# A change to a kernel

A Trainium2 kernel in raw Bass. Each change is traced through the code before it is run; then its result is given, and at the end why.

## The inputs

From the reference program:

~~~python
D_MODEL = 2048
BATCH = 1
SEQ = 256
DEPTH = 1
ATTN_HEADS = 8
HEAD_DIM = 128
ATTN_WIDTH = ATTN_HEADS * HEAD_DIM
CONV_WIDTH = D_MODEL // 2
CONV_K = 3
MOBA_BLOCK = 256
MOBA_TOP_K = 3
QUERY_CHUNK = 64
D_FF = 4 * D_MODEL
PLE_DIM = 256
RMS_EPS = 1e-6
IN_SIZES = (ATTN_WIDTH, ATTN_WIDTH, ATTN_WIDTH, CONV_WIDTH, CONV_WIDTH, CONV_WIDTH, D_MODEL, D_MODEL)
IN_COLS = sum(IN_SIZES)
N_MIXERS = 2
N_META = 16
CONV_WIDTH_2 = 31
HEAD_DIM_2 = 64
N_HEADS = D_MODEL // HEAD_DIM_2
N_KV_HEADS = N_HEADS // 8
GROUP = N_HEADS // N_KV_HEADS
WINDOW = 128
BLOCK = 128
N_BUCKETS = 32
MAX_DISTANCE = 128
D_FF_2 = ((8 * D_MODEL + 3 * 256 - 1) // (3 * 256)) * 256
QKV_WIDTH = (N_HEADS + 2 * N_KV_HEADS) * HEAD_DIM_2
LN_EPS = 1e-5
NEG_INF = -1e30
_drawn_inputs = setup_inputs
def setup_inputs(seed=0):
    out = dict(first_inputs(seed))
    for name, value in second_inputs(seed + 1).items():
        if name != "x":
            out[name + "_2"] = value
    return out
def setup_inputs(seed=0):
    import zlib
    import numpy as np
    out = dict(_drawn_inputs(seed))
    spreads = {}
    factors = {'g_q': 8.0,
     'g_k': 8.0,
     'g_ple': 8.0,
     'conv_b_in_2': 4.461,
     'conv_b_dw_2': 2.784,
     'conv_ln_g_2': 4.317,
     'conv_ln_b_2': 4.998,
     'conv_b_out_2': 3.063,
     'norm_mix_pre_2': 4.579,
     'norm_mix_post_2': 5.173,
     'norm_ffn_pre_2': 4.368,
     'norm_ffn_post_2': 6.367}
    for name, (base, spread) in spreads.items():
        noise = np.random.default_rng([zlib.crc32(name.encode()), seed]).standard_normal(out[name].shape)
        drawn = base * np.exp(spread * noise) if base else spread * noise
        out[name] = jnp.asarray(drawn.astype(out[name].dtype))
    for name, factor in factors.items():
        out[name] = (out[name] * factor).astype(out[name].dtype)
    return out
~~~

## The kernel

This version passes the check below. Parts that the changes do not touch are left out, as marked.

~~~python
from contextlib import ExitStack
import concourse.bass as bass
from concourse import mybir
F32 = mybir.dt.float32
F32R = mybir.dt.float32r
ALU = mybir.AluOpType
ACT = mybir.ActivationFunctionType
AX_X = mybir.AxisListType.X
ds = bass.ds
P = 128
D = 2048
T = 256
KT = D // P
# ... lines 14 to 16 left out
FF1 = 4 * D
PLE = 256
META = 16
TM = T + META
# ... lines 21 to 24 left out
NEG = -1e30
RING = 4
UNIT = 1024
HPW = 256
# ... lines 29 to 35 stand in the diff
CENTRE_TILES = 4
FIRST_CENTRED = 14
OUT_POOL = ((0, 0), (1, 0), (2, 1))
OUT_DVE = ((2, 0), (3, 0), (3, 1), (0, 1), (1, 1))
TURNED = ((0, 0), (1, 0), (2, 0), (3, 0), (2, 1), (3, 1), (0, 1), (1, 1))
XSLOTS = 4
def plan():
# ... lines 43 to 46 left out
    sizes += [("gate", 8, 4), ("conv2", 16, 4), ("out2", 8, 4)]
    for r, pairs in enumerate((8, 8, 6)):
        sizes += [(f"glu{r}", 2 * pairs, 4), (f"back{r}", 8, pairs // 2)]
    at, hp, unit = {}, 0, 0
    for name, n, per in sizes:
        at[name] = (hp, unit)
# ... lines 53 to 55 left out
def two_block_kernel(nc, io, out):
    at, _, UNITS = plan()
    with ExitStack() as ctx:
        def sb(name, shape, dt=F32, where=ctx):
            return where.enter_context(nc.sbuf_tensor(name, shape, dt))
        def sem(name):
            return ctx.enter_context(nc.semaphore(name))
        r = sb("r", [P, KT, T])
        A = sb("A", [P, KT, 2 * TM], F32R)
        B = sb("B", [P, KT, 2 * T], F32R)
# ... lines 66 to 72 left out
        acc = sb("acc", [P, 2 * T])
        var = sb("var", [P, 2 * T])
        root = sb("root", [P, 2 * T])
        rstd = sb("rstd", [P, TM])
# ... lines 77 to 80 left out
        taps2 = sb("taps2", [P, KT, TAPS2])
# ... lines 82 to 84 left out
            S = sb("S", [P, 3 * P], F32, early)
# ... lines 86 to 91 left out
        gp = ctx.enter_context(nc.psum_tensor("gp", [P, 4, 512], F32))
        xp = ctx.enter_context(nc.psum_tensor("xp", [P, 4, 512], F32))
        ones = ones_r[:].bitcast(F32)
# ... lines 95 to 120 left out
        cin2 = area(0, KT, LEN2)
        V = area(KT * LEN2, KT, T)
        U = area(KT * LEN2 + KT * T, KT, T)
        F = area(0, KT, T)
        diag_at = KT * LEN2 + KT * T
        diag_last = area(diag_at, PE_LAST, P)
        centre, minus_centre = var[:, T:2 * T], xp[:, 1, 0:T]
# ... lines 128 to 130 left out
        rt = work[:, KT * T:KT * T + 2 * D].rearrange("p (a d) -> p a d", a=2)
        ot = work[:, KT * T + 2 * D:KT * T + 4 * D].rearrange("p (a d) -> p a d", a=2)
        table_ahead = work[:, 12800:12803]
        post_rstd = xp[:, 1, 0:T]
        first_r = [gp[:, 2, 0:T], gp[:, 3, 0:T]]
# ... lines 136 to 141 left out
        def by_token(bank):
            return xp[:, bank, T:T + 8].rearrange("p (a t) -> p a t", t=2)
        vec = {}
        for row, name in enumerate(["g_mix", "g_mlp", "g_ple"]):
            vec[name] = (0, 16 * row)
        vec["b_in"], vec["b_dw"], vec["ln_g"], vec["ln_b"] = (0, 48), (0, 80), (0, 96), (0, 112)
# ... lines 148 to 153 stand in the diff
            return sum(DVE_END - first_tap(k) for k in range(i))
        def col(name, i):
            half, c = vec[name]
            return gv[:, half, ds(c + i, 1)]
        loaded = [sem(f"loaded{i}") for i in range(RING)]
        hi_ready, lo_ready, unit_used = sem("hi_ready"), sem("lo_ready"), sem("unit_used")
        cross_out, evacuated = sem("cross_out"), sem("evacuated")
        x_loaded = [sem(f"x_loaded{i}") for i in range(4)]
        v_loaded, late_loaded, gain_loaded = sem("v_loaded"), sem("late_loaded"), sem("gain_loaded")
        consts, consts0 = sem("consts"), sem("consts0")
# ... lines 164 to 170 stand in the diff
        r_updated, r_hi, r_ready = sem("r_updated"), sem("r_hi"), sem("r_ready")
        qk_sq, qk_sum, qk_var, qk_ln, qk_root = sem("qk_sq"), sem("qk_sum"), sem("qk_var"), sem("qk_ln"), sem("qk_root")
        qk_newton, qk_rstd, qk_hat, vh_ready = sem("qk_newton"), sem("qk_rstd"), sem("qk_hat"), sem("vh_ready")
        scored, masked, maxed, neg_max, expd = sem("scored"), sem("masked"), sem("maxed"), sem("neg_max"), sem("expd")
# ... lines 175 to 188 left out
        c2_normed, c2_sig, c2_pad = sem("c2_normed"), sem("c2_sig"), sem("c2_pad")
        tap_done, v_ready, last_halves = sem("tap_done"), sem("v_ready"), sem("last_halves")
        diag_ready, diag_last_ready, pe_tapped = sem("diag_ready"), sem("diag_last_ready"), sem("pe_tapped")
        seeded = sem("seeded")
        first_added, centre_sum, centre_ready, bias_ready = (sem("first_added"), sem("centre_sum"), sem("centre_ready"),
                                                             sem("bias_ready"))
# ... lines 195 to 215 left out
        W = {n: tiles(io[n]) for n in ("w_in", "w_attn_out", "w_conv_out", "w_o", "w_up", "w_down", "w_ple_gate",
# ... lines 217 to 220 left out
        def _(sp):
            def load(n, slot, src, first=False):
                if not first:
                    sp.wait_ge(lo_ready, n - RING + 1)
                dst = stage[:, slot, :].rearrange("p (k n) -> p k n", k=src.shape[1])
                sp.dma_start(dst, src).then_inc(loaded[slot], 16)
# ... lines 227 to 244 left out
            win = W["w_in"]
            xv = io["x"].rearrange("b (a p) d -> p (b a) d", p=P)
            for c in range(4):
                sp.dma_start(xt[:, :, 512 * c:512 * c + 512], xv[:, :, 512 * c:512 * c + 512]).then_inc(x_loaded[c], 16)
                load(c, c, win[:, 4 * c:4 * c + 4, 0:HPW], first=True)
# ... lines 250 to 255 left out
            half_panels("attn_out", W["w_attn_out"])
            half_panels("conv_out", W["w_conv_out"])
            sp.wait_ge(cb_mul, 4)
            sp.dma_start(p_raw, io["p"].rearrange("a b (k p) d -> p (a b k) d", p=P)).then_inc(late_loaded, 16)
            sp.wait_ge(vh_ready, HEADS)
            sp.dma_start(meta_raw, io["meta_tokens_2"]).then_inc(late_loaded, 16)
            panels("w_o", W["w_o"], 4, 0)
            with sp.Fori(0, 1) as _it:
                for u in range(4):
                    load(at["ple"][1] + u, u, W["w_ple_proj"][:, 0:2, 512 * u:512 * u + 512])
            with sp.Fori(0, 4) as rnd:
                with sp.Fori(0, 4) as it:
                    for j in range(2):
                        panel(at["up0"][1] + 64 * rnd + 8 * it + 4 * j, 0, W["w_up"], 0, KT,
                              rnd * D + it * (2 * HPW) + j * HPW)
                with sp.Fori(0, 4) as it:
                    for j in range(2):
                        for u in range(4):
# ... lines 274 to 285 stand in the diff
                if n == 8:
                    panels(f"back{rnd}", W["ffn_w_down_2"], 4, 0, row0=rnd * KT)
                else:
                    n0 = at["back2"][1]
                    with sp.Fori(0, 2) as it:
                        for j in range(4):
                            panel(n0 + 12 * it + 3 * j, 3 * j, W["ffn_w_down_2"], 2 * KT, 12, (4 * it + j) * HPW)
            def store(block, signal, n):
                c, t = block
                sp.wait_ge(signal, n)
                sp.dma_start(out.rearrange("b (a p) d -> p (b a) d", p=P)[:, t, 512 * c:512 * c + 512],
# ... lines 297 to 305 left out
            sp.wait_ge(stored, 16 * 8)
        @block.tensor
        def _(pe):
            def step(hp, j, n0, M, kt0=0, units=4, slot0=0, ready=None, after=None, single=False, hi_first=False, mid=None):
                for u in range(units):
                    slot = (slot0 + u) % RING
                    pe.wait_ge(hi_ready if hi_first else lo_ready, n0 + u + 1)
                    if u == 0 and not (isinstance(hp, int) and hp == 0):
                        pe.wait_ge(evacuated, XSLOTS + hp - 1)
                    for k in range(4):
# ... lines 316 to 319 left out
                        elif ready and k % 2 == 0:
                            pe.wait_ge(ready[0], ready[1] + ready[2] * u + ready[2] // 2 * (k // 2 + 1))
                        kt = kt0 + 4 * u + k
                        first, last = u == 0 and k == 0, u == units - 1 and k == 3
                        for m in range(2):
                            c = k * HPW + m * P
                            hi, lo = whi[:, slot, c:c + P], wlo[:, slot, c:c + P]
                            bank = gp[:, 2 * j + m, :]
                            nc.tensor.matmul(bank.rearrange("p (a t) -> p a t", a=2), hi, both_parts(M, kt),
                                             start=first, stop=False)
                            if not hi_first:
                                done = nc.tensor.matmul(bank[:, T:2 * T], lo, M[:, kt, 0:T], start=False, stop=last)
                    if hi_first:
                        pe.wait_ge(lo_ready, n0 + u + 1)
                        for k in range(4):
                            for m in range(2):
                                c = k * HPW + m * P
                                done = nc.tensor.matmul(gp[:, 2 * j + m, T:2 * T], wlo[:, slot, c:c + P], M[:, kt0 + 4 * u + k, 0:T],
                                                        start=False, stop=u == units - 1 and k == 3)
                    done.then_inc(unit_used, 1)
# ... lines 340 to 342 left out
            def body(phase, it, M, ready, hooks=None, kt0=0, single=False, hi_first=False, mid=None):
                hp0, n0 = at[phase]
                for j in range(2):
                    after = {u - 4 * j: f for u, f in (hooks or {}).items() if u // 4 == j}
# ... lines 347 to 355 stand in the diff
                    for i, src in enumerate(srcs):
                        c = column(t)
                        done = nc.tensor.matmul(xp[:, bank, c:c + 1], src[:, t * P:t * P + P], sums_of,
                                                start=(i == 0), stop=(i == len(srcs) - 1))
                return done
            def spread(n, o):
                for t in range(2):
                    pe.wait_ge(diag_made, 2 * n + t + 1)
                    done = nc.tensor.matmul(o[:, t * P:t * P + P], ones, token_diag[:, t * P:t * P + P], start=True, stop=True)
                done.then_inc(rstd_spread, 1)
            def keep_busy(n, bank):
                for _ in range(n):
                    nc.tensor.matmul(bank[:, 0:P], ones, ones, start=True, stop=True)
            pe.wait_ge(consts, 3)
            keep_busy(4, gp[:, 0, :])
            pe.wait_ge(gain_loaded, 16)
            nc.tensor.transpose(xp[:, 1, 0:KT], first_gain, ident[0:KT, 0:KT]).then_inc(vec_turned, 1)
            def turn_x(c):
# ... lines 374 to 376 left out
                if c == 3:
                    pe.wait_ge(h1_ready, 4)
                    pe.wait_ge(evacuated, 1)
                for kk in range(4):
                    for t in range(2):
                        kt = 4 * c + kk
                        done = nc.tensor.transpose(x_home(c)[:, kk, t * P:t * P + P], xt[:, t, kt * P:kt * P + P], ident[:])
                    if kk % 2:
                        done.then_inc(x_turned, 1)
            keep_busy(2, gp[:, 0, :])
# ... lines 387 to 439 left out
            for k in range(KT):
                done = nc.tensor.transpose(xp[:, 3, k * TAPS2:(k + 1) * TAPS2], taps_raw[:, k * P:k * P + P],
                                           ident[0:TAPS2, 0:TAPS2])
            done.then_inc(vec_turned, 1)
# ... lines 444 to 464 left out
            for k in range(KT):
                done = nc.tensor.transpose(xp[:, 2, k * META:(k + 1) * META], meta_raw[:, k * P:k * P + P],
                                           ident[0:META, 0:META])
            done.then_inc(late_turned, 1)
# ... lines 469 to 471 left out
            nc.tensor.matmul(xp[:, 1, 0:META], ones, meta_acc, start=True, stop=True).then_inc(meta_sum, 1)
            pe.wait_ge(p_ready, 1)
            hp0, n0 = at["ple"]
            for u in range(4):
                pe.wait_ge(lo_ready, n0 + u + 1)
                for j in range(2):
                    pair = 2 * u + j
                    if pair < 4:
                        pe.wait_ge(evacuated, XSLOTS + hp0 - 1 + pair // 2)
                    else:
                        pe.wait_ge(ple_out, pair - 3)
                    for m in range(2):
                        o = gp[:, pair % 4, m * T:m * T + T]
                        for k in range(2):
# ... lines 486 to 488 left out
                            done = nc.tensor.matmul(o, wlo[:, u, c:c + P], pT[:, k, 0:T], start=False, stop=(k == 1))
                    done.then_inc([ple_half, unit_used][j], 1)
# ... lines 491 to 502 left out
            def conv2(i, j, after=None):
                hp0, n0 = at["conv2"]
                for u in range(4):
# ... lines 506 to 516 stand in the diff
                        nc.tensor.matmul(o, hi, A[:, kt, TM:2 * TM], start=False, stop=False)
                        done = nc.tensor.matmul(o, lo, A[:, kt, 0:TM], start=False, stop=last)
                    done.then_inc(unit_used, 1)
                    for f in (after or {}).get(u, ()):
                        f()
            def taps(i, half, free=True, seed=True):
                def f():
                    pe.wait_ge(evacuated, XSLOTS + at["conv2"][0] + i + 1)
                    pe.wait_ge(diag_ready, PE_TAPS * i + PE_TAPS)
                    if seed:
                        pe.wait_ge(seeded, i + 1)
                    if free:
                        pe.wait_ge(v_ready, i - 1)
                    for a in range(PE_TAPS):
                        t = DVE_END + a
                        done = nc.tensor.matmul(xp[:, 2 + half, 0:T], diag[:, PE_TAPS * half + a, :],
                                                cin2[:, ds(i, 1), t:t + T].rearrange("p k t -> p (k t)"),
                                                start=(a == 0), stop=(a == PE_TAPS - 1))
                    done.then_inc(pe_tapped, 1)
                return f
            def sum_for_centre():
                pe.wait_ge(first_added, 1)
                pe.wait_ge(var_ready, 4)
                nc.tensor.matmul(xp[:, 0, 0:T], ones, acc[:, 0:T], start=True, stop=False)
                nc.tensor.matmul(xp[:, 0, 0:T], ones, acc[:, T:2 * T], start=False, stop=True).then_inc(centre_sum, 1)
            conv2(0, 0, {3: [lambda: column_sums(3)]})
            for i in range(1, 8):
                conv2(i, i % 2, {2 if i == 1 else 1: [taps(i - 1, (i - 1) % 2, free=i >= 3)],
                                 3: [sum_for_centre] if i == 6 else []})
            with pe.Fori(4, 7) as half:
# ... lines 547 to 551 left out
            pe.wait_ge(evacuated, XSLOTS + at["conv2"][0] + 16)
            pe.wait_ge(diag_last_ready, PE_LAST)
            pe.wait_ge(v_ready, 14)
            for a in range(PE_LAST):
                t = DVE_LAST + a
                done = nc.tensor.matmul(xp[:, 3, 0:T], diag_last[:, a, :], cin2[:, KT - 1, t:t + T],
                                        start=(a == 0), stop=(a == PE_LAST - 1))
            done.then_inc(pe_tapped, 1)
# ... lines 560 to 567 left out
            token_sums(2, lambda t: 4 + 2 * t + 1, [cross[:, 1, :]]).then_inc(stat_ready, 1)
            nc.tensor.matmul(xp[:, 0, 0:T], ones, V[:, KT - 1, :], start=False, stop=True).then_inc(last_sum, 1)
# ... lines 570 to 573 left out
            pe.wait_ge(acc_ready, 45)
# ... lines 575 to 578 left out
            token_sums(0, lambda t: 3 * t + 2, [root[:, T:2 * T]]).then_inc(stat_ready, 1)
# ... lines 580 to 590 left out
            def turn_r(t, o, tiles_of):
                for c in tiles_of:
                    for k in range(4):
                        done = nc.tensor.transpose(o[:, c, k * P:k * P + P], r[:, 4 * c + k, t * P:t * P + P], ident[:])
                done.then_inc(r_turned, 1)
# ... lines 596 to 602 left out
            def last_panel(t):
                a = t * P
                for m in range(2):
                    o = gp[:, 2 + t, m * T:m * T + T].rearrange("p (a t) -> p a t", a=2)
                    for u in range(3):
                        slot = (21 + u) % RING
                        pe.wait_ge(lo_ready, n0 + 21 + u + 1)
                        if t == 0 and m == 0 and u == 0:
                            pe.wait_ge(evacuated, XSLOTS + hp0 + 6)
                            pe.wait_ge(rt_copied, 1)
                        for k in range(4):
                            kt, c = 4 * u + k, k * HPW + m * P
                            done = nc.tensor.matmul(o, whi[:, slot, c:c + P], both_parts(B, kt)[:, :, a:a + P],
                                                    start=kt == 0, stop=kt == 11)
                            if t == 0:
                                done = nc.tensor.matmul(xp[:, 3, m * T:m * T + T], wlo[:, slot, c:c + P], B[:, kt, 0:T],
                                                        start=kt == 0, stop=kt == 11)
                done.then_inc(half_done, 1)
            def half_sums(t):
# ... lines 622 to 628 left out
                for m in range(2):
                    done = nc.tensor.matmul(gp[:, 0, 2 * t + 1:2 * t + 2], root[:, m * T + t * P:m * T + t * P + P], sums_of,
                                            start=(m == 0), stop=(m == 1))
                done.then_inc(stat_ready, 1)
            def turn_f(t, c):
                for k in range(4):
                    done = nc.tensor.transpose(xp[:, c, k * P:k * P + P], F[:, 4 * c + k, t * P:t * P + P], ident[:])
# ... lines 636 to 660 left out
        def _(act):
# ... lines 662 to 670 left out
            def take_cross(hp, j, units_done, waited=None, bias=None):
# ... lines 672 to 675 left out
                else:
                    for m in range(2):
                        last = nc.scalar.activation(cross[:, m, :], gp[:, 2 * j + m, T:2 * T], ACT.Identity, bias=bias(m))
# ... lines 679 to 698 left out
            def diagonal_of_tokens(k):
                act.wait_ge(rstd_ready, k + 1)
                for t in range(2):
                    nc.scalar.activation(token_diag[:, t * P:t * P + P], ident[:], ACT.Copy,
                                         scale=tok[:, 3, t:t + 1]).then_inc(diag_made, 1)
            def apply_gain(src, gain, k, h, done):
# ... lines 705 to 708 left out
                for m in range(2):
                    t = src[:, ds(2 * h + m, 1), :]
                    last = nc.scalar.activation(t, t, ACT.Copy, scale=col(gain, 2 * h + m))
# ... lines 712 to 716 left out
            def hi_of_x(c, half):
                act.wait_ge(x_turned, 2 * c + half + 1)
                for kk in (2 * half, 2 * half + 1):
                    nc.scalar.activation(A[:, 4 * c + kk, 0:T], x_home(c)[:, kk, :], ACT.Copy,
                                         scale=col("g_mix", 4 * c + kk)).then_inc(x_hi, 1)
# ... lines 722 to 826 left out
            nc.scalar.activation(pT[:, :, 0:T], xp[:, 1, :].rearrange("p (k t) -> p k t", k=2), ACT.Copy).then_inc(late_hi, 1)
            nc.scalar.activation(metaT[:].rearrange("p k t -> p (k t)"), xp[:, 2, 0:KT * META], ACT.Copy).then_inc(late_hi, 1)
            def hi_of_r(c0, M, gain, hp, meta=0):
                act.wait_ge(r_updated, c0 + hp + 1)
                for m in range(2):
                    nc.scalar.activation(part(M, 0, 2 * hp + m, 1, meta), r[:, ds(2 * hp + m, 1), :], ACT.Copy,
                                         scale=col(gain, 2 * hp + m)).then_inc(r_hi, 1)
# ... lines 834 to 840 left out
            for u in range(4):
                for j in range(2):
                    pair = 2 * u + j
                    act.wait_ge(*[(ple_half, u + 1), (unit_used, n0 + u + 1)][j])
                    nc.scalar.activation(PP[:, 2 * pair:2 * pair + 2, :], gp[:, pair % 4, :].rearrange("p (m t) -> p m t", m=2),
                                         ACT.Copy).then_inc(ple_out, 1)
# ... lines 847 to 851 left out
            nc.scalar.activation(root[:, T:TM], var[:, T:TM], ACT.Ln).then_inc(meta_act, 1)
            act.wait_ge(meta_act, 1)
            nc.scalar.activation(root[:, T:TM], root[:, T:TM], ACT.Exp, scale=-0.5).then_inc(meta_act, 1)
            def ffn1(rnd, last):
                hp0, n0 = at["up0"]
                with act.Fori(0, 4) as it:
                    for j in range(2):
# ... lines 859 to 862 left out
                        nc.scalar.activation(part(A, 0, 4 * it + 2 * j, 2), s[:, j, :, 0:T], ACT.Copy).then_inc(up_hi, 1)
# ... lines 864 to 882 left out
            nc.scalar.activation(A[:, :, 0:META], metaT, ACT.Copy).then_inc(meta_hi, 1)
# ... lines 884 to 901 left out
            def gates(i):
                act.wait_ge(c2_normed, i + 1)
                nc.scalar.activation(s[:, i % 2, 0, :], gp[:, 2 * (i % 2) + 1, 0:TM], ACT.Sigmoid,
                                     bias=col("b_in", KT + i)).then_inc(c2_sig, 1)
            def diagonals(i):
                if i >= 2:
                    act.wait_ge(pe_tapped, i - 1)
                for a in range(PE_TAPS):
                    nc.scalar.activation(diag[:, PE_TAPS * (i % 2) + a, :], ident[:], ACT.Copy,
                                         scale=taps2[:, i, DVE_END + a:DVE_END + a + 1]).then_inc(diag_ready, 1)
            def last_diagonals(a, b):
                for t in range(a, b):
                    nc.scalar.activation(diag_last[:, t, :], ident[:], ACT.Copy,
                                         scale=taps2[:, KT - 1, DVE_LAST + t:DVE_LAST + t + 1]).then_inc(diag_last_ready, 1)
            def bias_minus_centre(i):
                if i > FIRST_CENTRED:
                    act.wait_ge(tap_done, taps_before(i - 1) + 1)
                nc.scalar.activation(minus_centre, centre, ACT.Identity, scale=-1.0, bias=col("b_dw", i)).then_inc(bias_ready, 1)
            def seed(i):
                act.wait_ge(evacuated, XSLOTS + at["conv2"][0] + i + 1)
                if i >= 2:
# ... lines 923 to 928 stand in the diff
                    act.wait_ge(ln_sq_added, h - 1)
                nc.scalar.activation(tile_squares[h % 2].rearrange("p (m t) -> p m t", m=2), V[:, 2 * h:2 * h + 2, :],
                                     ACT.Square).then_inc(ln_sq, 1)
            def last_squares_of_v(i):
                act.wait_ge(v_ready, i + 1)
                act.wait_ge(ln_sq_added, 6)
                nc.scalar.activation(cross[:, i - 14, :], V[:, i, :], ACT.Square).then_inc(ln_sq, 1)
            squares_at = {8: (0,), 9: (1,), 10: (2,), 11: (3,), 13: (4,), 15: (5,)}
            n0 = at["conv2"][1]
            act.wait_ge(meta_ready, 1)
            for i in range(16):
# ... lines 940 to 943 left out
                if i >= 1:
                    gates(i - 1)
                if i == 7:
                    act.wait_ge(centre_sum, 1)
                    nc.scalar.activation(centre, xp[:, 0, 0:T], ACT.Copy, scale=1.0 / (CENTRE_TILES * P)).then_inc(centre_ready, 1)
# ... lines 949 to 951 left out
                elif i >= 1:
                    seed(i - 1)
                hi(1)
# ... lines 955 to 966 stand in the diff
            nc.scalar.activation(table_ahead[:, 1:2], ones_r[:, 0:1].bitcast(F32), ACT.Sqrt)
            last_squares_of_v(15)
            act.wait_ge(last_sum, 1)
            nc.scalar.activation(v_mean, xp[:, 0, 0:T], ACT.Copy, scale=1.0 / D).then_inc(mean_ready, 1)
# ... lines 971 to 973 left out
            def silu(kt, o):
                nc.scalar.activation(o, V[:, kt, :], ACT.Silu, scale=col("ln_g", kt), bias=col("ln_b", kt)).then_inc(ln_silu, 1)
            for kt in range(2):
                act.wait_ge(ln_normed, kt + 1)
                silu(kt, xp[:, kt, 0:T])
                act.wait_ge(ln_silu, kt + 1)
                nc.scalar.activation(part(A, 0, kt, 1), xp[:, kt, 0:T].unsqueeze(1), ACT.Copy).then_inc(ln_hi, 1)
            for c in range(1, 8):
# ... lines 982 to 987 left out
                nc.scalar.activation(part(A, 0, 2 * c, 2), ln_home(c), ACT.Copy).then_inc(ln_hi, 2)
# ... lines 989 to 1009 left out
            act.wait_ge(unit_used, n + 4)
            act.wait_ge(evacuated, XSLOTS + hp0 + 7)
# ... lines 1012 to 1014 left out
            for m in range(2):
                act.wait_ge(*[(half_added, 1), (evacuated, XSLOTS + hp0 + 8)][m])
# ... lines 1017 to 1022 left out
            for m in range(2):
                act.wait_ge(first_sum, m + 1)
                nc.scalar.activation(part(A, 0, m, 1), first_r[m].unsqueeze(1), ACT.Copy, scale=col("ffn_pre", m)).then_inc(r_hi, 1)
            for h in range(1, 8):
# ... lines 1027 to 1029 left out
                for m in range(2):
                    nc.scalar.activation(gained_r(h)[:, m, :], r[:, 2 * h + m, :], ACT.Copy,
                                         scale=col("ffn_pre", 2 * h + m)).then_inc(post_gained, 1)
                act.wait_ge(post_gained, 2 * h)
                nc.scalar.activation(part(A, 0, 2 * h, 2), gained_r(h), ACT.Copy).then_inc(r_hi, 2)
            for m in range(2):
                nc.scalar.activation(r[:, m, :], first_r[m], ACT.Copy).then_inc(first_kept, 1)
# ... lines 1037 to 1043 left out
            def glu_high(c, it, gate):
                act.wait_ge(glu_mul, 2 * c + 2)
                nc.scalar.activation(B[:, ds(2 * it, 2), 0:T], gate, ACT.Copy).then_inc(glu_hi, 1)
# ... lines 1047 to 1065 left out
            nc.scalar.activation(rt[:, 0, :], xp[:].rearrange("p b f -> p (b f)"), ACT.Copy).then_inc(rt_copied, 1)
# ... lines 1067 to 1090 left out
            def last_gain(t):
                act.wait_ge(last_sq, t + 2)
                for m in range(2):
                    f = F[:, KT - 2 + m, t * P:t * P + P]
                    last = nc.scalar.activation(f, f, ACT.Copy, scale=col("ffn_post", KT - 2 + m))
# ... lines 1096 to 1099 left out
            def scaled_block(i):
# ... lines 1101 to 1103 left out
                nc.scalar.activation(ot[:, t, 512 * c:512 * c + 512], xp[:, c, :], ACT.Copy,
                                     scale=tok[:, 3, t:t + 1]).then_inc(scaled, 1)
# ... lines 1106 to 1120 left out
        def _(dve):
            def take_lo(n, slot):
                dve.wait_ge(hi_ready, n + 1)
                nc.vector.tensor_tensor(wlo[:, slot, :], stage[:, slot, :], whi[:, slot, :].bitcast(F32),
                                        ALU.subtract).then_inc(lo_ready, 1)
# ... lines 1126 to 1181 left out
            for c in range(4):
                for kk in range(4):
                    kt = 4 * c + kk
# ... lines 1185 to 1283 left out
            def beside_taps(i, it, first_unit):
                units = dict(beside(i))
# ... lines 1286 to 1313 left out
            def conv_out_tail(hp, h, j):
# ... lines 1315 to 1317 left out
                nc.vector.tensor_tensor(t, t, GC[:, ds(2 * h, 2), :], ALU.mult).then_inc(gc_y, 1)
                dve.wait_ge(gc_y, h + 1)
                dve.wait_ge(ga_y, 8)
                nc.vector.tensor_tensor(t, t, GA[:, ds(2 * h, 2), :], ALU.add).then_inc(merged, 1)
# ... lines 1322 to 1359 left out
            nc.vector.tensor_scalar(var[:, T:TM], xp[:, 1, 0:META], 4.0 / D, 4.0 * RMS_EPS, ALU.mult, ALU.add).then_inc(meta_var, 1)
            def ffn1(rnd, last):
# ... lines 1362 to 1375 left out
                with dve.Fori(0, 4) as it:
                    for j in range(2):
                        convert(n0 + 64 * rnd + 8 * it + 4 * j)
                        update_r(hp0 + 16 * rnd + 2 * it + j, 2 * it + j, j, 8, B if last else None, "g_ple")
# ... lines 1380 to 1382 left out
            def gate_tail(hp, it, j):
                h, t, rr = 2 * it + j, s[:, j, :, 0:T], r[:, ds(4 * it + 2 * j, 2), :]
                add_up(hp, j, t)
                nc.vector.tensor_tensor(t, t, by_rstd(), ALU.mult).then_inc(gate_normed, 1)
                if j or not isinstance(it, int) or it:
                    lo_of_r(16, A, "mix_pre", h - 1, META)
                dve.wait_ge(gate_sig, h + 1)
                nc.vector.tensor_tensor(t, t, PP[:, ds(4 * it + 2 * j, 2), :], ALU.mult).then_inc(gate_mul, 1)
# ... lines 1391 to 1402 left out
            take_lo(n + 4 + RING + 3, 3)
            variance(3, 3, RMS_EPS)
            dve.wait_ge(c2_pad, 1)
            n2 = at["conv2"][1]
            def scaled_pair(i):
# ... lines 1408 to 1424 stand in the diff
                    o, x, w = bank[:, T - T * (t % 2):2 * T - T * (t % 2)], cin2[:, i, t:t + T], taps2[:, i, t:t + 1]
                    if t - 2 >= t0:
# ... lines 1427 to 1434 stand in the diff
            def both_sums(i, bank, n, signal):
# ... lines 1436 to 1454 stand in the diff
            dve.wait_ge(stat_ready, 5)
            mean_sq, v = tok[:, 0, :], by_token(3)[:, 1, :]
            nc.vector.tensor_reduce(tok[:, 0:2, :], xp[:, 2, 0:8].rearrange("p (b t a) -> p b t a", b=2, t=2), AX_X,
                                    ALU.add).then_inc(sums_folded, 1)
            dve.wait_ge(sums_folded, 1)
            nc.vector.scalar_tensor_tensor(mean_sq, mean_sq, 4.0 / D ** 2, mean_sq, ALU.mult, ALU.mult).then_inc(mean_sq_taken, 1)
            dve.wait_ge(mean_sq_taken, 1)
            nc.vector.scalar_tensor_tensor(v, tok[:, 1, :], 4.0 / D, mean_sq, ALU.mult, ALU.subtract).then_inc(var_ready, 1)
            token_newton_step(4, 0, 3)
            def ln_scale(kt, n):
                v = V[:, kt:kt + n, :]
                dve.wait_ge(mean_taken, kt // 2 + 1)
                nc.vector.tensor_tensor(v, v, ln_rstd.unsqueeze(1).broadcast_to([P, n, T]), ALU.mult).then_inc(ln_normed, 1)
            def ln_low(kt, o):
                n = o.shape[1]
                dve.wait_ge(ln_hi, kt + n)
                nc.vector.tensor_tensor(part(A, 1, kt, n), o, part(A, 0, kt, n).bitcast(F32), ALU.subtract).then_inc(ln_ready, n)
# ... lines 1472 to 1490 left out
            for m in range(2):
                dve.wait_ge(*[(half_crossed, 1), (cross_out, hp0 + 8 - no_cross[0])][m])
                nc.vector.tensor_tensor(U[:, KT - 2 + m, :], gp[:, 2 + m, 0:T], cross[:, m, :],
                                        ALU.add).then_inc([half_added, evacuated][m], 1)
            dve.wait_ge(stat_ready, 6)
# ... lines 1496 to 1498 left out
            nc.vector.tensor_scalar(v, total, 4.0 / D, 4.0 * RMS_EPS, ALU.mult, ALU.add).then_inc(var_ready, 1)
# ... lines 1500 to 1606 left out
            def token_total(t):
                dve.wait_ge(stat_ready, 8 + t)
                nc.vector.tensor_reduce(w[t], gp[:, 0, 2 * t:2 * t + 2], AX_X, ALU.add).then_inc(token_var, 1)
            def token_scale(t):
                dve.wait_ge(token_var, 2 * t + 1)
                nc.vector.tensor_scalar(v[t], w[t], 4.0 / D, 4.0 * RMS_EPS, ALU.mult, ALU.add).then_inc(token_var, 1)
# ... lines 1613 to 1643 left out
            nc.vector.tensor_copy(rt[:, 1, 0:512], gp[:, 0, :]).then_inc(rt_rest, 1)
# ... lines 1645 to 1651 left out
        def _(pool):
# ... lines 1653 to 1662 left out
            for c in (0, 2):
                last = nc.gpsimd.affine_select(out=mask[:, c * P:c * P + P], in_=mask[:, c * P:c * P + P],
                                               compare_op=ALU.is_ge, fill=NEG, base=0, pattern=[[-1, P]],
                                               channel_multiplier=1)
            last.then_inc(consts, 1)
            def clear(n):
                if n:
                    pool.wait_ge(stat_ready, n)
                nc.gpsimd.memset(acc[:], 0.0).then_inc(acc_ready, 1)
            def two(x):
                return x[:, :].rearrange("p (m t) -> p m t", m=2)
            def add_squares(k, h, src, nsq, steps=1):
                nc.gpsimd.tensor_tensor(two(sq), src, src, ALU.mult).then_inc(squared, 1)
                pool.wait_ge(squared, nsq + h + 1)
# ... lines 1677 to 1686 stand in the diff
                if not isinstance(h, int) or h >= 1:
                    pool.wait_ge(qk_sum, h)
                x = qkv[:, 0:2, ds(h, 1), :].rearrange("p a h t -> p (a h) t")
                nc.gpsimd.tensor_tensor(two(sq), x, x, ALU.mult).then_inc(qk_sq, 1)
# ... lines 1691 to 1704 left out
            def values(h):
                if not isinstance(h, int) or h >= 1:
                    pool.wait_ge(turned, h)
                pool.wait_ge(qkv_ready, 12)
                nc.gpsimd.tensor_copy(vh[:].unsqueeze(1), qkv[:, 2, ds(h, 1), :]).then_inc(vh_ready, 1)
# ... lines 1710 to 1717 left out
                refine(h)
            values(HEADS - 1)
            def squares_of_r(k, c0, nsq):
                clear(k)
# ... lines 1722 to 1727 stand in the diff
            nc.gpsimd.memset(rstd[:, 0:META], 1.0)
            mt, my, mv = sq[:, 0:META], root[:, T:TM], var[:, T:TM]
            pool.wait_ge(meta_act, 2)
            nc.gpsimd.tensor_tensor(mt, my, my, ALU.mult).then_inc(meta_step, 1)
# ... lines 1732 to 1737 left out
            half, c = vec["mix_pre"]
            nc.gpsimd.tensor_tensor(metaT, metaT, gv[:, half, c:c + KT].unsqueeze(2).broadcast_to([P, KT, META]),
# ... lines 1740 to 1744 left out
            nc.gpsimd.tensor_tensor(A[:, :, TM:TM + META], metaT, A[:, :, 0:META].bitcast(F32), ALU.subtract).then_inc(meta_ready, 1)
            squares_of_r(3, 40, 24)
            pool.wait_ge(gate_mul, 8)
            nc.gpsimd.memset(cin2[:, :, 0:PAD2], 0.0).then_inc(c2_pad, 1)
            def take_lo(n, slot):
                pool.wait_ge(hi_ready, n + 1)
                nc.gpsimd.tensor_tensor(wlo[:, slot, :], stage[:, slot, :], whi[:, slot, :].bitcast(F32),
                                        ALU.subtract).then_inc(lo_ready, 1)
            n0 = at["conv2"][1]
            pool.wait_ge(lo_ready, n0 + RING)
            def add_first():
                pool.wait_ge(v_ready, CENTRE_TILES)
                pool.wait_ge(stat_ready, 4)
                nc.gpsimd.tensor_tensor(two(acc), V[:, 0:2, :], V[:, 2:4, :], ALU.add).then_inc(first_added, 1)
            def take_centre(h):
                pool.wait_ge(centre_ready, 1)
                pool.wait_ge(v_ready, 2 * h + 2)
                v = V[:, 2 * h:2 * h + 2, :]
                nc.gpsimd.tensor_tensor(v, v, centre.unsqueeze(1).broadcast_to([P, 2, T]), ALU.subtract).then_inc(centred, 1)
            def add_v(h):
                pool.wait_ge(v_ready, 2 * h + 2)
                v = V[:, 2 * h:2 * h + 2, :]
                pool.wait_ge(centred, h + 1)
                if h == 3:
                    nc.gpsimd.tensor_tensor(two(acc), V[:, 4:6, :], v, ALU.add).then_inc(ln_v_added, 1)
                else:
                    pool.wait_ge(ln_v_added, h - 3)
                    nc.gpsimd.tensor_tensor(two(acc), two(acc), v, ALU.add).then_inc(ln_v_added, 1)
# ... lines 1773 to 1778 left out
                      8: {1: [lambda: take_centre(2)], 3: [lambda: add_sq(0)]}, 9: {3: [lambda: add_sq(1)]},
                      10: {0: [lambda: take_centre(3)], 3: [lambda: add_sq(2)]}, 11: {0: [lambda: add_v(3)], 3: [lambda: add_sq(3)]},
                      12: {0: [lambda: take_centre(4)], 3: [lambda: add_v(4)]}, 13: {3: [lambda: add_sq(4)]},
                      14: {0: [lambda: take_centre(5)], 3: [lambda: add_v(5)]}, 15: {1: [lambda: add_sq(5)]}}
# ... lines 1783 to 1789 stand in the diff
            add_v(6)
            add_sq(6)
            pool.wait_ge(ln_v_added, 4)
            nc.gpsimd.tensor_tensor(acc[:, 0:T], acc[:, 0:T], acc[:, T:2 * T], ALU.add).then_inc(ln_folded, 1)
# ... lines 1794 to 1797 left out
            nc.gpsimd.tensor_tensor(acc[:, 0:T], acc[:, 0:T], V[:, KT - 2, :], ALU.add).then_inc(ln_folded, 1)
            pool.wait_ge(ln_sq, 8)
            nc.gpsimd.tensor_tensor(sq[:, 0:T], sq[:, 0:T], cross[:, 0, :], ALU.add).then_inc(ln_folded, 1)
            pool.wait_ge(mean_ready, 1)
            for h in range(8):
                if h == 2:
# ... lines 1804 to 1809 stand in the diff
                add_squares(4, h, U[:, 2 * h:2 * h + 2, :], 32, 2 if h == 6 else 1)
            pool.wait_ge(lo_ready, at["glu0"][1] + RING - 1)
            take_lo(at["glu0"][1] + RING - 1, RING - 1)
# ... lines 1813 to 1815 left out
                nc.gpsimd.tensor_tensor(o, o, U[:, 2 * h:2 * h + 2, :], ALU.add).then_inc(r_updated, 1)
            clear(6)
            for h in range(8):
# ... lines 1819 to 1824 stand in the diff
                add_squares(6, h, F[:, 2 * h:2 * h + 2, :], 39, 2 if h == 6 else 1)
            nc.gpsimd.tensor_tensor(acc[:, 0:T], acc[:, 0:T], acc[:, T:2 * T], ALU.add).then_inc(acc_folded, 1)
            for i, (c, t) in enumerate(OUT_POOL):
# ... lines 1828 to 1830 left out
_INS = ["x", "p", "g_mix", "w_in", "g_q", "g_k", "w_conv", "w_attn_out", "w_conv_out", "w_o", "g_mlp", "w_up", "w_down",
        "g_ple", "w_ple_gate", "w_ple_proj", "meta_tokens_2", "conv_w_in_2", "conv_b_in_2", "conv_w_dw_2", "conv_b_dw_2",
        "conv_ln_g_2", "conv_ln_b_2", "conv_w_out_2", "conv_b_out_2", "norm_mix_pre_2", "norm_mix_post_2",
        "norm_ffn_pre_2", "norm_ffn_post_2", "ffn_w_gate_2", "ffn_w_up_2", "ffn_w_down_2"]
def kernel(**inputs):
# ... lines 1836 to 1841 left out
    for name in _INS:
        a = _np.ascontiguousarray(inputs[name])
        arrays[f"in_{name}"] = a
        io[name] = nc.dram_tensor(f"in_{name}", a.shape, _mybir.dt.from_np(a.dtype), kind="ExternalInput").ap()
    out = nc.dram_tensor("out_0", (1, T, D), F32, kind="ExternalOutput").ap()
# ... lines 1847 to 1849 left out
~~~

## The check

Each version is built for the chip and then run in the instruction-level simulator with its race detector on. The run must end, and the outputs must be finite and agree with the reference within bounds. A version can fail by a data race, a semaphore race, a deadlock, NaN or inf, wrong values, a read of memory that it has not written, or a refusal by the build. The simulator fills memory that was never written with NaN and refuses most reads of bytes that still belong to an earlier tile.

## Change 1, to the kernel above

~~~diff
--- before.py
+++ after.py
@@ -29,7 +29,7 @@
 PAD2 = TAPS2 - 1 - META
 LEN2 = PAD2 + META + T
 PE_TAPS = 2
-PE_LAST = 21
+PE_LAST = 23
 DVE_END = TAPS2 - PE_TAPS
 DVE_LAST = TAPS2 - PE_LAST
 REST = 15
@@ -148,6 +148,8 @@
         for row, name in enumerate(["b_out", "mix_pre", "mix_post", "ffn_pre", "ffn_post"]):
             vec[name] = (1, 16 * row)
         vec["g_q"], vec["g_k"], vec["w_conv"] = (1, 80), (1, 81), (1, 82)
+        def unit_of_tile(u, last):
+            return (8 * (u % 2), 1 - u // 2) if last else (8 * (u // 2), u % 2)
         def first_tap(i):
             return 1 if i < FIRST_CENTRED else 0
         def taps_before(i):
@@ -164,7 +166,7 @@
         x_turned, x_hi, h1_ready = sem("x_turned"), sem("x_hi"), sem("h1_ready")
         early_hi, acc_folded = sem("early_hi"), sem("acc_folded")
         vec_turned, vec_ready = sem("vec_turned"), sem("vec_ready")
-        acc_ready, squared = sem("acc_ready"), sem("squared")
+        acc_ready, squared, sums_of_two = sem("acc_ready"), sem("squared"), sem("sums_of_two")
         stat_ready, var_ready, root_ready = sem("stat_ready"), sem("var_ready"), sem("root_ready")
         inverse_ready = sem("inverse_ready")
         newton, rstd_ready = sem("newton"), sem("rstd_ready")
@@ -274,12 +276,16 @@
                             load(at["down0"][1] + 64 * rnd + 8 * it + 4 * j + u, u,
                                  W["w_down"][:, ds(rnd * KT + 4 * u, 4), ds(it * (2 * HPW) + j * HPW, HPW)])
             panels("gate", W["w_ple_gate"], 4, 0)
-            with sp.Fori(0, 8) as it:
+            def tile_units(it, j, last=False):
+                for u in range(4):
+                    k0, half = unit_of_tile(u, last)
+                    load(at["conv2"][1] + 8 * it + 4 * j + u, u,
+                         W["conv_w_in_2"][:, k0:k0 + 8, ds((2 * it + j) * P + half * D, P)])
+            with sp.Fori(0, 7) as it:
                 for j in range(2):
-                    for u in range(4):
-                        k0 = 8 * (u // 2)
-                        load(at["conv2"][1] + 8 * it + 4 * j + u, u,
-                             W["conv_w_in_2"][:, k0:k0 + 8, ds((2 * it + j) * P + (u % 2) * D, P)])
+                    tile_units(it, j)
+            tile_units(7, 0)
+            tile_units(7, 1, last=True)
             panels("out2", W["conv_w_out_2"], 4, 0)
             for rnd, n in enumerate((8, 8, 6)):
                 pairs(f"glu{rnd}", W["ffn_w_gate_2"], rnd * D, W["ffn_w_up_2"], rnd * D, n)
@@ -347,9 +353,8 @@
                     step(hp0 + 2 * it + j, j, n0 + 8 * it + 4 * j, M, kt0, ready=ready, after=after,
                          single=single and j == 0, hi_first=hi_first, mid=mid if j == 0 else None)
             def column_sums(k):
-                pe.wait_ge(acc_ready, 9 * (k + 1))
-                nc.tensor.matmul(xp[:, 0, 0:T], ones, acc[:, 0:T], start=True, stop=False)
-                nc.tensor.matmul(xp[:, 0, 0:T], ones, acc[:, T:2 * T], start=False, stop=True).then_inc(stat_ready, 1)
+                pe.wait_ge(sums_of_two, min(k, 4) + 1)
+                nc.tensor.matmul(xp[:, 0, 0:T], ones, acc[:, 0:T], start=True, stop=True).then_inc(stat_ready, 1)
             sums_of = ones_r[:, 0:1].bitcast(F32)
             def token_sums(bank, column, srcs):
                 for t in range(2):
@@ -506,11 +511,12 @@
                     pe.wait_ge(lo_ready, n0 + 4 * i + u + 1)
                     if u == 0:
                         pe.wait_ge(evacuated, XSLOTS + hp0 + i - 1)
-                    o = gp[:, 2 * j + u % 2, 0:TM]
+                    k0, half = unit_of_tile(u, isinstance(i, int) and i == 15)
+                    o = gp[:, 2 * j + half, 0:TM]
                     for k in range(8):
-                        kt = 8 * (u // 2) + k
+                        kt = k0 + k
                         first, last = kt == 0, kt == KT - 1
-                        if u % 2 == 0:
+                        if half == 0:
                             pe.wait_ge(r_ready, 32 + kt + 1)
                         hi, lo = whi[:, u, k * P:k * P + P], wlo[:, u, k * P:k * P + P]
                         nc.tensor.matmul(o, hi, A[:, kt, 0:TM], start=first, stop=False)
@@ -923,6 +929,9 @@
                     act.wait_ge(v_ready, i - 1)
                 nc.scalar.activation(xp[:, 2 + i % 2, T:2 * T], cin2[:, i, 0:T], ACT.Identity, scale=taps2[:, i, 0:1],
                                      bias=col("b_dw", i)).then_inc(seeded, 1)
+            def second_seed():
+                act.wait_ge(evacuated, XSLOTS + at["conv2"][0] + 16)
+                nc.scalar.activation(gp[:, 0, 0:T], cin2[:, KT - 1, 1:1 + T], ACT.Copy, scale=taps2[:, KT - 1, 1:2]).then_inc(seeded, 1)
             def squares_of_v(h):
                 act.wait_ge(centred, h + 1)
                 if h >= 2:
@@ -955,12 +964,14 @@
                 diagonals(i)
                 for h in squares_at.get(i, ()):
                     squares_of_v(h)
+                if i == 15:
+                    gates(15)
                 hi(2)
                 if i >= 1:
                     last_diagonals(min(2 * i - 2, PE_LAST), min(2 * i, PE_LAST))
                 if i == 15:
-                    gates(15)
                     bias_minus_centre(15)
+                    second_seed()
                 hi(3)
             squares_of_v(6)
             last_squares_of_v(14)
@@ -1408,17 +1419,22 @@
                 dve.wait_ge(unit_used, n2 + 4 * i + 4)
                 g = gp[:, 2 * (i % 2):2 * (i % 2) + 2, 0:TM]
                 nc.vector.tensor_tensor(g, g, rstd[:].unsqueeze(1).broadcast_to([P, 2, TM]), ALU.mult).then_inc(c2_normed, 1)
+            def scaled_half(half, units, n):
+                dve.wait_ge(unit_used, n2 + 4 * 15 + units)
+                g = gp[:, 2 + half, 0:TM]
+                nc.vector.tensor_tensor(g, g, rstd[:], ALU.mult).then_inc(c2_normed, 1)
             def gated(i):
                 dve.wait_ge(c2_sig, i + 1)
+                if i == 15:
+                    dve.wait_ge(c2_normed, 17)
                 nc.vector.scalar_tensor_tensor(cin2[:, i, PAD2:LEN2], gp[:, 2 * (i % 2), 0:TM], col("b_in", i),
                                                s[:, i % 2, 0, :], ALU.add, ALU.mult).then_inc(evacuated, 1)
-            def taps(i, a, b, bank, n=DVE_END, pe_first=True):
+            def taps(i, a, b, bank, n=DVE_END):
                 t0, done = first_tap(i), taps_before(i)
                 last_odd = n - 1 - n % 2
                 if a == t0:
                     dve.wait_ge(evacuated, XSLOTS + at["conv2"][0] + i + 1)
-                    if pe_first:
-                        dve.wait_ge(pe_tapped, i + 1)
+                    dve.wait_ge(pe_tapped, i + 1)
                     if i >= FIRST_CENTRED:
                         dve.wait_ge(bias_ready, i - FIRST_CENTRED + 1)
                 for t in range(a, b):
@@ -1427,8 +1443,6 @@
                         dve.wait_ge(tap_done, done + t - 2 - t0 + 1)
                     if t == 0:
                         nc.vector.scalar_tensor_tensor(o, x, w, minus_centre, ALU.mult, ALU.add).then_inc(tap_done, 1)
-                    elif t == 1 and not pe_first:
-                        nc.vector.tensor_scalar(o, x, w, None, ALU.mult).then_inc(tap_done, 1)
                     else:
                         nc.vector.scalar_tensor_tensor(V[:, i, :] if t == last_odd else o, x, w, o,
                                                        ALU.mult, ALU.add).then_inc(tap_done, 1)
@@ -1436,19 +1450,38 @@
                 dve.wait_ge(tap_done, taps_before(i) + n - first_tap(i))
                 nc.vector.tensor_tensor(V[:, i, :], bank[:, T:2 * T], V[:, i, :], ALU.add).then_inc(signal, 1)
             for i in range(16):
-                scaled_pair(i)
-                if i >= 1:
+                if i < 15:
+                    scaled_pair(i)
+                    if i >= 1:
+                        taps(i - 1, REST, REST + 2, xp[:, 2 + (i - 1) % 2, :])
+                    gated(i)
+                else:
+                    scaled_half(0, 4, 17)
+                    gated(i)
                     taps(i - 1, REST, REST + 2, xp[:, 2 + (i - 1) % 2, :])
-                gated(i)
                 if i >= 1:
                     taps(i - 1, REST + 2, DVE_END, xp[:, 2 + (i - 1) % 2, :])
                     both_sums(i - 1, xp[:, 2 + (i - 1) % 2, :], DVE_END, v_ready)
-                if i < 15:
+                if i < 14:
                     taps(i, first_tap(i), REST, xp[:, 2 + i % 2, :])
+                elif i == 14:
+                    taps(14, 0, REST // 2, xp[:, 2, :])
+                    scaled_half(1, 2, 16)
+                    taps(14, REST // 2, REST, xp[:, 2, :])
             no_cross[0] = 16
-            last = gp[:, 0, :]
-            taps(15, 0, DVE_LAST, last, DVE_LAST, pe_first=False)
-            both_sums(15, last, DVE_LAST, last_halves)
+            last, done = gp[:, 0, :], taps_before(15)
+            dve.wait_ge(bias_ready, 2)
+            last_odd = DVE_LAST - 1 - DVE_LAST % 2
+            for t in (0, *range(2, DVE_LAST)):
+                o, x, w = last[:, T - T * (t % 2):2 * T - T * (t % 2)], cin2[:, KT - 1, t:t + T], taps2[:, KT - 1, t:t + 1]
+                if t == 3:
+                    dve.wait_ge(seeded, 15)
+                elif t >= 2:
+                    dve.wait_ge(tap_done, done + max(t - 2, 1))
+                nc.vector.scalar_tensor_tensor(V[:, KT - 1, :] if t == last_odd else o, x, w, o if t else minus_centre,
+                                               ALU.mult, ALU.add).then_inc(tap_done, 1)
+            dve.wait_ge(tap_done, done + DVE_LAST - 1)
+            nc.vector.tensor_tensor(V[:, KT - 1, :], last[:, T:2 * T], V[:, KT - 1, :], ALU.add).then_inc(last_halves, 1)
             dve.wait_ge(last_halves, 1)
             dve.wait_ge(pe_tapped, 16)
             nc.vector.tensor_tensor(V[:, KT - 1, :], xp[:, 3, 0:T], V[:, KT - 1, :], ALU.add).then_inc(v_ready, 1)
@@ -1677,10 +1710,14 @@
                 pool.wait_ge(acc_ready, 9 * k + h + 1)
                 nc.gpsimd.tensor_tensor(acc[:], acc[:], sq[:], ALU.add).then_inc(acc_ready, steps)
                 pool.wait_ge(acc_ready, 9 * k + h + 1 + steps)
+            def add_halves(k):
+                pool.wait_ge(acc_ready, 9 * k + 9)
+                nc.gpsimd.tensor_tensor(acc[:, 0:T], acc[:, 0:T], acc[:, T:2 * T], ALU.add).then_inc(sums_of_two, 1)
             clear(0)
             for h in range(8):
                 pool.wait_ge(evacuated, h // 2 + 1)
                 add_squares(0, h, r[:, 2 * h:2 * h + 2, :], 0)
+            add_halves(0)
             nc.gpsimd.memset(cin[:, :, 0:2], 0.0).then_inc(consts, 1)
             def squares(h):
                 pool.wait_ge(qkv_ready, 8)
@@ -1722,6 +1759,7 @@
                 with pool.Fori(0, 8) as h:
                     pool.wait_ge(r_updated, c0 + h + 1)
                     add_squares(k, h, r[:, ds(2 * h, 2), :], nsq)
+                add_halves(k)
             pool.wait_ge(late_hi, 2)
             nc.gpsimd.tensor_tensor(meta_sq, metaT, metaT, ALU.mult).then_inc(meta_step, 1)
             squares_of_r(1, 0, 8)
@@ -1783,7 +1821,8 @@
             nc.gpsimd.memset(sq[:], LN_EPS * D / (2 * P))
             for i in range(16):
                 for u in range(RING):
-                    take_lo(n0 + RING + 4 * i + u, u)
+                    if i < 15 or u < 3:
+                        take_lo(n0 + RING + 4 * i + u, u)
                     for f in beside.get(i, {}).get(u, ()):
                         f()
             take_centre(6)
@@ -1804,6 +1843,7 @@
                     pool.wait_ge(newton, 9)
                 v = V[:, 2 * h:2 * h + 2, :]
                 nc.gpsimd.tensor_tensor(v, v, v_mean.unsqueeze(1).broadcast_to([P, 2, T]), ALU.subtract).then_inc(mean_taken, 1)
+            take_lo(n0 + RING + 63, 3)
             clear(5)
             for h in range(7):
                 pool.wait_ge(evacuated, XSLOTS + at["out2"][0] + h + 1)
@@ -1819,6 +1859,7 @@
                 pool.wait_ge(post_sq, h + 1)
                 pool.wait_ge(acc_ready, 9 * 5 + h + 1)
                 nc.gpsimd.tensor_tensor(two(acc), two(acc), U[:, 2 * h:2 * h + 2, :], ALU.add).then_inc(acc_ready, 1)
+            add_halves(5)
             clear(7)
             for h in range(7):
                 pool.wait_ge(r_updated, 63 + h + 1)
~~~

### Trace

1. Hunks in order.
   - `PE_LAST` 21→23, so `DVE_LAST` becomes 8 (`diag_last`, `cin2`, xp bank 3).
   - `unit_of_tile` added.
   - Semaphore `sums_of_two` added.
   - SP conv2 loads: `Fori(0, 7)` plus tiles 14 and 15.
   - `column_sums` waits on `sums_of_two` and reads only `acc[:, 0:T]`.
   - PE `conv2` uses `unit_of_tile`.
   - ACT `second_seed` writes gp bank 0; `gates(15)` moves before `hi(2)`.
   - DVE `scaled_half`, `gated`, `taps` and the last-tile loop change (gp banks 0, 2, 3).
   - Pool adds `add_halves` and moves the last conv2-phase `take_lo`.

2. Taps. `TAPS2` is 31, so `PAD2` is 14 and `LEN2` is 286. `diag_at` = 16·286 + 16·256 = 8672. The area now ends at 8672 + 23·128 = 11616, below `table_ahead` at 12800 and inside U's 4096 columns. `last_diagonals` gives (0,2) at i=1, (20,22) at i=11, (22,23) at i=12, then empty ranges, 23 increments in all. PE reads t = 8..30, and 30 + 256 = 286 stays inside a row. The place of `tile_squares` is left out.

3. Column sums. Each round of `acc_ready` counts one clear and eight adds. Rounds 0..3 end at 9, 18, 27, 36, which are the values `add_halves(k)` waits for. The LayerNorm round ends at 45 (clear 37, then 7 adds, one with 2 steps). `clear(6)` makes 46 and eight adds make 54 = 9·5+9. So `sums_of_two` reaches 1, 2, 3, 4, 5. `min(k, 4) + 1` gives 1..4 for k = 0..3 and 5 for k = 5. Could Pool clear `acc` under the matmul? `clear(n)` waits `stat_ready` n, and `add_first` waits 4. The sum of both halves is unchanged mathematically.

4. Unit order. For tiles 0..14, u = 0..3 gives (0,0), (0,1), (8,0), (8,1), as before. For tile 15 it gives (0,1), (8,1), (0,0), (8,0). SP loads the same k0 and half for tile 15 with column 1920 + half·2048. SP's loop covers tiles 0..13, then 14 and 15. On PE, half 1 goes to gp bank 3 with `first` at kt=0 in u=0 and `last` at kt=15 in u=1; half 0 does the same in u=2 and 3 on bank 2. `pe.Fori(4, 7)` covers tiles 8..13; the calls for 14 and 15 are in left-out lines, and the `isinstance` test needs the literal 15 there.
   - PE waits `r_ready` only for half 0, so for tile 15 the first such wait comes at u=2. Those values were already awaited by tile 0 on the same queue.

5. Splitting tile 15. `scaled_pair` runs for 0..14, making `c2_normed` 15. `scaled_half(1, 2, 16)` waits 62 units and makes 16. `gates(15)` waits 16 and reads bank 3. `scaled_half(0, 4, 17)` waits 64 units and makes 17. `gated(15)` waits `c2_sig` 16 and `c2_normed` 17, which closes its same-engine read of bank 2. While DVE scales bank 3, PE writes bank 2, so the banks differ.

6. Is there a cycle? DVE `taps(14, 0, 7)` needs `pe_tapped` 15, posted after unit 1 of tile 15, and `bias_ready` 1. ACT's `gates(15)` needs unit 62 and DVE's half scale. PE's units 2 and 3 use lo parts that Pool makes at its i=14. ACT's `bias_minus_centre(15)` needs only the first tap of tile 14. `second_seed` needs `evacuated` for tile 15, which needs `c2_sig` 16 (already issued) and PE's 64th unit. Every wait points backwards.

7. Last-tile loop, t in (0, 2, 3, 4, 5, 6, 7). The increments are done+1..done+7. t=2 waits done+1 (t=0). t=3 waits `seeded` 15: 14 seeds for tiles 0..13, then `second_seed`. t=4 waits done+2 (t=2), t=5 done+3 (t=3), t=6 done+4, t=7 done+5. `last_odd` is 7, so t=7 writes V, and the final add waits done+7. Bank 0 columns 0:T hold t=1 from ACT before t=3 reads them.
   - Does DVE read `cin2[:, 15]` safely without the removed `evacuated` wait? Between lie taps 15..28 of tile 14 and the `both_sums` wait for their `tap_done`, completed on a strict FIFO engine after `gated(15)`.

8. Bank 0: can ACT's `second_seed` (columns 0:T) meet DVE's t=0 or t=2 (columns T:2T)? The Trainium skill's PSUM page says two engines at one bank × quadrant at once collide even at disjoint columns. `bias_ready` 2 is posted before `second_seed`, so no semaphore orders them until t=3. However, the seed becomes ready when `gated(15)` completes, and DVE then runs 14 more taps and a sum of tile 14 before t=0. ACT has a single activation to do. They do not meet in time, though a purely order-based bank test would object.

9. Moved `take_lo(n0 + 67, 3)`. Pool makes out2's units 0..2 at i=15 and unit 3 after the eight mean subtractions. PE unit 3 waits `lo_ready` n0+68. Slot 3 of `stage` and `whi` cannot be replaced meanwhile, since SP's next slot-3 load waits that lo. Could DVE post unit 4's lo first and satisfy the wait wrongly? SP may load unit 4 after `lo_ready` n0+65, and its hi part may follow. Before the change, `stat_ready` 5 placed DVE after Pool's unit 3; now `mean_taken` 8 precedes it only. DVE's first out2 conversion and its waits are left out, so this stays open. If it comes after all `ln_scale` calls, Pool's single subtraction precedes it in time.

10. Pool's `clear(5)` follows the moved call without a new dependency on it. Pool's mean loop needs nothing from out2's PE work, so delaying unit 3 makes no cycle.

11. Weighing. Counts, shapes and unit order agree throughout. Two risks remain: the `lo_ready` handover at out2's unit 4, a possible semaphore race decided by unprinted lines, and the shared gp bank 0, separated by time but not by a wait until t=3. The riskiest new access is t=3's read of the seeded half, closed by `dve.wait_ge(seeded, 15)`. The forecast is a pass with moderate confidence.

Verdict before the run: it passes the check (chance of passing: 60 in 100).

### Result

The version failed with a data race.

~~~text
PsumBankConflict: PSUM bank conflict (core 0): DVE WRITE(gp) and the earlier Activation WRITE(gp) both use PSUM bank 0, partitions 0-31, and nothing orders them: the earlier instruction is Activation instruction #1045 and engine DVE is only synchronized with Activation instructions through #1044.
Prior Instruction I-11383 : ACT Activation wait:S[evacuated]>=156 out=[dt.float32@gp_set:[[2048, 128], [1, 256]]] in=[dt.float32@work_set+4291:[[12804, 128], [1, 256]], 0, dt.float32@taps2_set+466:[[496, 128], [1, 1]], 0] func=ActivationFunctionType.Copy  update:S[seeded]++1
Current Instruction I-15626 : DVE TensorScalarPtr wait:S[bias_ready]>=2 out=[dt.float32@gp_set+256:[[2048, 128], [1, 256]]] in=[dt.float32@work_set+4290:[[12804, 128], [1, 256]], dt.float32@taps2_set+465:[[496, 128], [1, 1]], dt.float32@xp_set+512:[[2048, 128], [1, 256]]] op0=AluOpType.mult reverse0=False op1=AluOpType.add reverse1=False apply_transpose=False is_tensor_scalar_addr=False is_scalar_tensor_tensor=True is_tensor_tensor_scan=False negate_second_output=False  update:S[tap_done]++1
~~~

## Trying a fix

Step 8 names this pair: ACT #1045, `second_seed`, in gp columns 0:T, and DVE I-15626, the t=0 tap at offset 256. `bias_ready` 2 covers ACT only through #1044. Distance in time is no order, so `seeded` 15 has to be awaited before t=0 instead of at t=3.

~~~diff
--- before.py
+++ after.py
@@ -1472,10 +1472,9 @@
             last, done = gp[:, 0, :], taps_before(15)
             dve.wait_ge(bias_ready, 2)
+            dve.wait_ge(seeded, 15)
             last_odd = DVE_LAST - 1 - DVE_LAST % 2
             for t in (0, *range(2, DVE_LAST)):
                 o, x, w = last[:, T - T * (t % 2):2 * T - T * (t % 2)], cin2[:, KT - 1, t:t + T], taps2[:, KT - 1, t:t + 1]
-                if t == 3:
-                    dve.wait_ge(seeded, 15)
-                elif t >= 2:
+                if t >= 2:
                     dve.wait_ge(tap_done, done + max(t - 2, 1))
                 nc.vector.scalar_tensor_tensor(V[:, KT - 1, :] if t == last_odd else o, x, w, o if t else minus_centre,
~~~

The wait puts every DVE access to gp bank 0 in the last loop after the seed. The seed itself waits only for `evacuated` of tile 15, which DVE posts in `gated(15)`, and for ACT work already needed by `bias_ready` 2, so no cycle arises. t=3 now waits for done+1, already reached. The `lo_ready` handover of step 9 remains the main risk, since left-out lines decide it. Chance of passing: 77 in 100.

The patched version passed the check.

The pass confirms that the bank conflict is gone and that no count or later fault stops the check; nothing was run on a chip. The patch cures the fault by a real order. It gives up the overlap of the seed with t=0 and t=2. Placing `second_seed()` before `bias_minus_centre(15)` looks like another place to mend; it was not run.

## Why change 1 failed

The Trainium skill's PSUM page has the deciding rule: two engines on one bank × quadrant need an order, disjoint columns included. Before the change `taps(15, ..., pe_first=False)` had DVE write t=1 itself, so both halves of the bank belonged to one engine's queue.

On a chip (not run) the skill page gives `PSUM_COLLISION` and mostly dropped writes if the accesses overlap in time. DVE first works through the rest of tile 14, so an overlap may be rare; nothing excludes it.

The trace in hindsight. Step 8 found the pair and the missing order, then closed it on timing: "They do not meet in time, though a purely order-based bank test would object." The check is such a test, and the step itself had written that "no semaphore orders them until t=3". Its timing also counts from `gated(15)`, but t=0 waits for `bias_ready` 2, which ACT posts right in front of the seed. If ACT comes late to `bias_minus_centre(15)`, DVE has already finished tile 14, and that post lets t=0 go just as the seed starts. Step 11 repeated the error with "separated by time but not by a wait".

Of bank 0, step 7 asked only whether t=3 reads seeded bytes, which its wait covers, and not whether t=0 may enter the bank. Step 11's riskiest access was thus the wrong one.

Step 9 left open a `lo_ready` handover at out2's unit 4; the patched version keeps those lines and no race was reported there. Step 3 calls the round that ends at 45 the LayerNorm round, but the printed `add_squares(4, h, U[:, 2 * h:2 * h + 2, :], 32, 2 if h == 6 else 1)` sums the squares of out2's output for the RMS norm; its counts hold.

To carry over. When a change lets a second engine write part of a PSUM bank, find the waits that order its write against each of the other engine's accesses to the same bank and quadrant, reads included and whichever columns are touched, and never accept elapsed time in place of a wait.
